# A change to a kernel

A Trainium2 kernel in raw Bass. Each change is traced through the code before it is run; then its result is given, and at the end why.

## The inputs

From the reference program:

~~~python
D_MODEL = 2048
BATCH = 1
SEQ = 256
DEPTH = 1
GRID_W = 64
CTX_LEN = 256
EPS = 1e-6
A_WIDTH = D_MODEL // 2
A_HEAD = 64
A_HEADS = A_WIDTH // A_HEAD
A_DECAY_RANK = 64
A_ICLR_RANK = 64
A_LN_EPS = 64e-5
B_WIDTH = D_MODEL // 2
B_HEADS = 4
B_KEY = B_WIDTH // 2
B_DK = B_KEY // B_HEADS
B_DV = B_WIDTH // B_HEADS
B_GATE_RANK = 16
B_GATE_NORM = 16.0
B_CHUNK = 64
IN_SIZES = (3 * A_WIDTH, A_WIDTH, 2 * A_DECAY_RANK, 2 * A_ICLR_RANK,
            B_KEY, B_KEY, B_WIDTH, B_WIDTH, 2 * B_GATE_RANK, D_MODEL, D_MODEL)
P_IN = 3 * A_WIDTH + A_WIDTH + 2 * A_DECAY_RANK + 2 * A_ICLR_RANK + 2 * B_KEY + 2 * B_WIDTH + 2 * B_GATE_RANK + 2 * D_MODEL
_first_inputs = first_inputs
_narrow_inputs = first_inputs
DEPTH_2 = 2
HEAD_DIM = 128
ROPE_THETA = 10000.0
NORM_EPS = 1e-6
A_HEADS_2 = 8
A_WIDTH_2 = A_HEADS_2 * HEAD_DIM
DIL_CONFIGS = ((128, 1), (512, 4), (2048, 16))
B_VDIM = 2 * HEAD_DIM
B_WIDTH_2 = B_HEADS * B_VDIM
Q_BLOCK = 128
C_HEADS = D_MODEL // HEAD_DIM
def setup_inputs(seed=0):
    out = dict(first_inputs(seed))
    for name, value in second_inputs(seed + 1).items():
        if name != "x":
            out[name + "_2"] = value
    return out
def setup_inputs(seed=0):
    import zlib
    import numpy as np
    out = dict(_drawn_inputs(seed))
    spreads = {}
    factors = {'norm_ab_2': 4.393, 'subln_ab_2': 8.0, 'norm_c_2': 8.0, 'final_norm_2': 2.84}
    for name, (base, spread) in spreads.items():
        noise = np.random.default_rng([zlib.crc32(name.encode()), seed]).standard_normal(out[name].shape)
        drawn = base * np.exp(spread * noise) if base else spread * noise
        out[name] = __import__('jax').numpy.asarray(drawn.astype(out[name].dtype))
    for name, factor in factors.items():
        out[name] = (out[name] * factor).astype(out[name].dtype)
    return out
~~~

## The kernel

This version passes the check below. Parts that the changes do not touch are left out, as marked.

~~~python
import itertools
import math
from contextlib import ExitStack
import concourse.bass as bass
from concourse import mybir
F32 = mybir.dt.float32
F32R = mybir.dt.float32r
ALU = mybir.AluOpType
ACT = mybir.ActivationFunctionType
AX = mybir.AxisListType
P = 128
T = 256
# ... lines 13 to 17 left out
C = 64
# ... lines 19 to 38 left out
NARROW = 32
# ... lines 40 to 61 left out
def build(nc, stream, narrow, xT, par, pair_par, gk_w, consts, consts2, outT):
    ctx = ExitStack()
    with ctx:
        def sb(name, cols, dt=F32, parts=P):
            return ctx.enter_context(nc.sbuf_tensor(name, [parts, cols], dt))
# ... lines 67 to 81 left out
        ps = ctx.enter_context(nc.psum_tensor("ps", [P, 8, 512], F32))
# ... lines 83 to 86 left out
            def wait(self, eng, value):
                eng.wait_ge(self.sem, value + self.base)
# ... lines 89 to 125 left out
        def split_hi(act, slot, s):
# ... lines 127 to 135 left out
            nc.scalar.activation(high, raw[slot], ACT.Copy).then_inc(hi_done, 1)
# ... lines 137 to 155 left out
        def parts_copy(act, held, bank):
            return nc.scalar.activation(held, ps[:, bank, T:], ACT.Copy)
        def parts_sum(dve, held, bank):
            return nc.vector.tensor_tensor(ps[:, bank, 0:T], ps[:, bank, 0:T], held, ALU.add)
        def mm_wide(pe, slot, s, bank, hl, k0, first, last, tile_ready=None):
# ... lines 161 to 173 left out
        both = slice(0, 2)
# ... lines 175 to 334 left out
        def act_row(act, q):
# ... lines 336 to 338 left out
            nc.scalar.activation(row[:, q % 2, :], ps[:, 1 - q % 2, 0:P], ACT.Copy).then_inc(s_row, 1)
# ... lines 340 to 367 left out
        def act_narrow(act, n):
            act.wait_ge(nraw_in[n], 16)
            nc.scalar.activation(nhi[:, n, 0:NW], nraw[n], ACT.Copy).then_inc(nhi_done, 1)
        def act_mod(act):
# ... lines 372 to 378 left out
            nc.scalar.activation(part, ps[:, 7, :], ACT.Copy).then_inc(s_part, 1)
# ... lines 380 to 423 left out
        def pe_lora(pe, kt):
# ... lines 425 to 430 left out
            cols = slice(NARROW * k, NARROW * k + P)
            nc.tensor.matmul(ps[:, 4, :], nhi[:, half, cols], ahi[:, :, kt, :], **ends[0])
            nc.tensor.matmul(ps[:, 4, :], nhi[:, half, cols], alo[:, :, kt, :], start=False, stop=False)
            ins = nc.tensor.matmul(ps[:, 4, :], nlo[:, half, cols], ahi[:, :, kt, :], **ends[1])
# ... lines 435 to 444 left out
        def act_lora(act):
# ... lines 446 to 452 left out
            nc.scalar.activation(LWA[:, 1, :], ps[:, 3, :], ACT.Copy).then_inc(s_lcp, 1)
# ... lines 454 to 458 left out
            for n in range(2):
                split_lo(pool, 2 * n, 2 * n)
                split_lo(pool, 2 * n + 1, 2 * n + 1)
                pool_narrow(pool, n)
        place = [0]
        def area(cols):
            a = place[0]
            place[0] += cols
            assert place[0] <= WORK, place[0]
            return W[:, a:a + cols]
        YA = area(KT // 2 * T).rearrange("p (k t) -> p k t", t=T)
        dd = "p (d t) -> p d t"
        turns = [area(1024).rearrange(dd, d=2) for _ in range(2)]
        halves = [area(512) for _ in range(2)]
        KA = area(1024).rearrange(dd, d=2)
        assert place[0] == KEYS_AT
        BE = area(1024).rearrange(dd, d=2)
        MB = area(1024).rearrange(dd, d=2)
        YY = area(1024).rearrange(dd, d=2)
        XT = area(1024).rearrange(dd, d=2)
        TA, CW = MB, YY
        YY5 = YY[:, 0, 0:T].rearrange("p (b t) -> p b t", b=2)
        MK = area(1024).rearrange(dd, d=2)
        BKR = area(1024)
        BKR5 = BKR.rearrange("p (h d b c t) -> p h b d c t", h=2, b=2, d=2, c=2)
        tok1 = area(1024)
        tok2 = area(1024)
        BT = tok1.rearrange("p (d c f) -> p d c f", d=2, c=4)
        KTK = tok2.rearrange("p (d c f) -> p d c f", d=2, c=4)
        VT = area(512).rearrange("p (c f) -> p c f", c=4)
        assert place[0] == SUMS_AT
        RR, UU = area(P), area(P)
        SD = area(P).rearrange(dd, d=2)
        ST = area(256).rearrange("p (b d v) -> p b d v", b=2, d=2)
        decays = [area(16).rearrange("p (q d) -> p q d", d=2) for _ in range(2)]
        kck = area(1024)
        kc, kkn = kck[:, 0:512], kck[:, 512:]
        rc, vc = area(256), area(512)
        zt, zs, bon, bonp = area(256), area(256), area(256), area(256)
        pad0 = area(396)
        padk = pad0.rearrange("p (y x) -> p y x", y=6)
        padr = area(396).rearrange("p (y x) -> p y x", y=6)
        padc = area(258)
        params = [area(NPP) for _ in range(2)]
        hpar = area(8)
        ysum, ydev, ytmp, yrs = (tok2[:, T * n:T * n + T] for n in range(4))
        kst_ = small[:, 64:68]
        one = cns[:, CN["one"]].rearrange("p (d t) -> p d t", d=2)
        merge = cns[:, CN["merge"]].rearrange("p (l d t) -> p l d t", l=4, d=2)
        last = cns[:, CN["last"]].rearrange("p (d t) -> p d t", d=2)
        strict = cns[:, CN["strict"]].rearrange("p (d t) -> p d t", d=2)
        incl = cns[:, CN["incl"]].rearrange("p (d t) -> p d t", d=2)
        eye = cns[:, CN["eye"]]
        keep = cns[:, CN["keep"]]
        ORDER = ((4, 5, 6, 7, 0, 1, 2, 3), (7, 6, 5, 4, 3, 2, 1, 0))
        LEVELS = 5
        names = ("pst_in:16 hp:3 pad_k:2 pad_v:2 pad_r:1 conv_k:12 conv_v:12 conv_r:9 kk:1 kksq:1 "
                 "nrm_mm:1 lnn:1 rsn:1 kkn_ok:1 lora_mm:4 tw_ok:2 ta_ok:2 logw:1 cw:2 exps:2 ar_ok:4 dec_ok:3 "
                 "be1:1 be_ok:1 kd:1 kd2:1 ka_ok:1 rho_ok:1 bon1:1 bon_ok:1 zc:1 tz:1 z_ok:1 bonus_mm:1 bonp_ok:1 "
                 "prod_b:1 prod_a:1 prod_k:2 prod_q:2 ev_mb:2 ev_x1:2 ev_x:2 ev_mk:2 ev_q:2 "
                 "t_mm:10 xt_ev:10 y_mm:9 y_ev:9 x_mm:8 x_up:8 xtf_mm:1 xtf:2 "
                 "bt_mm:2 kt_mm:2 vt_mm:1 bt_ok:2 kt_ok:2 vt_ok:1 rhs_mm:8 rhs_ev:8 u_mm:8 u_ev:8 s_mm:7 st_ok:13 "
                 "kept:12 rho_mm:4 taken:7 out_mm:1 ys1:1 ys_ok:1 mean_mm:1 dev_ok:1 dsq:1 var_mm:1 lnv:1 rsv:1 y1:1 y2:1 pair_done:1 "
                 "kconst=3 pad_zero=3 headr=1 ksh:1 ksl:1 mh=7 ml=7 vh=7 ysq=7 bh:1 bl:1")
        R = counts("r", names, PAIRS)
        def pair_unit(j, n):
            return S_PAIR + j * U_PAIR + n
        def sp_pairs(sp):
            for i in range(PAIRS):
                if i < 2:
                    sp.dma_start(params[i], pair_par[i]).then_inc(R["pst_in"].sem, 16)
                for n in range(0 if i else 5, U_PAIR):
                    s = pair_unit(i, n)
                    sp.wait_ge(lo_done, s - RING + 1)
                    load_unit(sp, s % RING, U_BASE + s)
        def side(n):
            return slice(C * n, C * n + C)
        def quarter(n, d):
            return slice(C * n + H * d, C * n + H * d + H)
        def cell(h, a, b=0):
            o = (h * 4 + a * 2 + b) * C
            return slice(o, o + C)
        def chunk(c):
            return slice(C * c, C * c + C)
        H = C // 2
        def cell_x(d, h, a, e):
            o = (((h * 2 + a) * 2 + d) * 2 + e) * C
            return slice(o, o + C)
        def spaced(x, n):
            return x.rearrange("p (q g m) -> p q g m", g=16, m=1 << n)
        def halved(x, n, d):
            return x.rearrange("p (q two m) -> p q two m", two=2, m=1 << n)[:, :, d, :]
        def pieces(pe, s, out, sel, k0, per):
            high, low = parts_of(s)
            pe.wait_ge(lo_done, s + 1)
            for k in range(UK):
                mh, ml = ahi[:, sel, k0 + k, :], alo[:, sel, k0 + k, :]
                nc.tensor.matmul(out, high[:, k, :], mh, start=k0 + k == 0, stop=False)
                nc.tensor.matmul(out, high[:, k, :], ml, start=False, stop=False)
                ins = nc.tensor.matmul(out, low[:, k, :], mh, start=False, stop=k0 + k == KT - 1)
                if k == UK - 1:
                    ins.then_inc(unit_used, 1)
                if (k + 1) % per == 0:
                    yield
        def key_bank(j):
            return 1 if j else 5
        def proj(pe, j):
            def tile(n, out, sel, per):
                for u in range(2):
                    yield from pieces(pe, pair_unit(j, n + u), out, sel, UK * u, per)
            if j:
                R["pad_v"].wait(pe, 2 * j)
            else:
                pe.wait_ge(s_root, 1)
            yield from tile(0, ps[:, key_bank(j), :], both, 1)
            if j:
                R["bonp_ok"].wait(pe, j)
            yield from tile(2, ps[:, 0, 0:T], 0, 2)
            if j:
                R["pad_k"].wait(pe, 2 * j + 2)
            yield from tile(4, ps[:, 1, :], both, 1)
            R["lnn"].wait(pe, j + 1)
            yield from tile(6, ps[:, 0, 0:T], 0, 2)
        def gla_first(pe):
            R["pad_v"].wait(pe, 2 * PAIRS)
            for u in range(2):
                yield from pieces(pe, S_GLA + u, ps[:, 1, :], both, UK * u, 1)
            R["bonp_ok"].wait(pe, PAIRS)
            for n in range(2):
                for u in range(2):
                    yield from pieces(pe, S_GLA + 2 + 2 * n + u, ps[:, 0, T * n:T * n + T], 0, UK * u, 2)
            for u in range(2):
                yield from pieces(pe, S_GLA + 6 + u, ps[:, 2, :], both, UK * u, 1)
        def pe_lora_out(pe, j, a):
            for d in range(2):
                nc.tensor.matmul(ps[:, 6 + d, :], params[j % 2][side(d), PP_W2 + P * a:PP_W2 + P * a + P],
                                 LWA[side(d), a, :], start=True, stop=True).then_inc(R["lora_mm"].sem, 1)
        def head_sum(out, high, low):
            nc.tensor.matmul(out, headr, high, start=True, stop=False)
            return nc.tensor.matmul(out, headr, low, start=False, stop=True)
        def pe_knorm(pe, j):
            if not j:
                R["headr"].wait(pe, 1)
            R["ksl"].wait(pe, j + 1)
            R["pad_r"].wait(pe, j + 1)
            head_sum(ps[:, 0, :], key_hi, key_lo).then_inc(R["nrm_mm"].sem, 1)
        def both_ways(q):
            for d in range(2):
                c = ORDER[d][q]
                for h in range(2):
# ... lines 609 to 616 stand in the diff
            def fill(n):
                for _ in range(n):
                    next(feed, None)
            def square(left, right, bank):
                for d in range(2):
                    for c in range(8):
                        for h in range(2):
                            ins = nc.tensor.matmul(ps[side(c % 2), bank + h, cell(d, c // 4, c // 2 % 2)],
                                                   left[side(h), d, chunk(c)], right[side(h), d, chunk(c)],
                                                   start=True, stop=True)
                return ins
            def keys(h):
                for d in range(2):
                    for c in range(8):
                        ins = nc.tensor.matmul(ps[side(c % 2), 7, cell(d, c // 4, c // 2 % 2)],
                                               KA[side(h), d, chunk(c)], AL[side(h), d, chunk(c)], start=True, stop=True)
                ins.then_inc(R["prod_k"].sem, 1)
            def queries(h):
                for kind, vec in enumerate((BE, KA)):
                    for d in range(2):
                        for c in range(4):
                            o = ((d * 2 + kind) * 2 + c // 2) * C
                            ins = nc.tensor.matmul(ps[side(c % 2), 7, o:o + C], vec[side(h), d, chunk(c)],
                                                   RHO[side(h), d, chunk(c)], start=True, stop=True)
                ins.then_inc(R["prod_q"].sem, 1)
            def merged(lv, d):
                for h, a, e, b in cells():
                    o = (h * 2 + a) * H
                    ins = nc.tensor.matmul(ps[side(e), 2 + 2 * d + b, o:o + H], MB[side(b), d, cell(h, a, e)],
                                           halved(X[side(b), cell_x(d, h, a, e)], lv, d), start=True, stop=True)
                ins.then_inc(R["y_mm"].sem, 1)
            def merged_last():
                for h, a, e, b, d in itertools.product(range(2), repeat=5):
                    o, m, x = (h * 2 + a) * H, cell(h, a, e).start + H * (1 - d), cell_x(d, h, a, e).start + H * d
                    p = quarter(b, d)
                    ins = nc.tensor.matmul(ps[quarter(e, 1 - d), 2 + b, o:o + H], MB[p, d, m:m + H], X[p, x:x + H],
                                           start=True, stop=True)
                ins.then_inc(R["y_mm"].sem, 1)
            def grown(lv, d):
                for h, a, b, e in cells():
                    y = ((b * 2 + h) * 2 + a) * H
                    ins = nc.tensor.matmul(spaced(ps[side(b), 2 + 2 * d + e, :], lv)[:, :, h * 2 + a, :],
                                           XT[side(e), d, cell(h, a, b)],
                                           YY[side(e), d, y:y + H].rearrange("p (q m) -> p q m", m=1 << lv),
                                           start=True, stop=True)
                ins.then_inc(R["x_mm"].sem, 1)
            def grown_last():
                for h, a, b, e, d in itertools.product(range(2), repeat=5):
                    o, y = ((h * 2 + a) * 2 + b) * H, (h * 2 + a) * H
                    x = cell(h, a, b).start + H * (1 - d)
                    p = quarter(e, 1 - d)
                    ins = nc.tensor.matmul(ps[quarter(e, d), 4, o:o + H], YY5[p, b, y:y + H], XT[p, d, x:x + H],
                                           start=True, stop=True)
                ins.then_inc(R["xtf_mm"].sem, 1)
            def turn_tiles(lv):
                R["xt_ev"].wait(pe, i * 10 + 2 * lv - 2)
                if lv == 2 and i:
                    R["lnv"].wait(pe, i)
                for d, t, b in itertools.product(range(2), range(4), range(2)):
                    o, x = C * (4 * d + t), P * (t * 2 + d)
                    ins = nc.tensor.transpose(ps[:, (6, 0)[b], o:o + C], X[side(b), x:x + P], ident[side(b), side(b)])
# ... lines 678 to 690 left out
            def to_tokens(lv):
                if lv == 1:
                    turned(BE[:, 0, :]).then_inc(R["bt_mm"].sem, 1)
                elif lv == 2:
                    R["ev_mk"].wait(pe, i * 2 + 1)
                    turned(BE[:, 1, :]).then_inc(R["bt_mm"].sem, 1)
                elif lv == 3:
                    R["ev_mk"].wait(pe, i * 2 + 2)
                    turned(KA[:, 0, :]).then_inc(R["kt_mm"].sem, 1)
                elif lv == 4:
                    R["ev_q"].wait(pe, i * 2 + 1)
                    turned(KA[:, 1, :]).then_inc(R["kt_mm"].sem, 1)
                else:
                    R["ev_q"].wait(pe, i * 2 + 2)
                    R["conv_v"].wait(pe, i * 12 + 12)
                    turned(vc).then_inc(R["vt_mm"].sem, 1)
            def products(lv):
                if lv == 1:
                    R["bt_ok"].wait(pe, i * 2 + 1)
                    keys(0)
                elif lv == 2:
                    R["bt_ok"].wait(pe, i * 2 + 2)
                    keys(1)
                elif lv == 3:
                    R["kt_ok"].wait(pe, i * 2 + 1)
                    R["rho_ok"].wait(pe, i + 1)
                    queries(0)
                elif lv == 4:
                    R["kt_ok"].wait(pe, i * 2 + 2)
                    queries(1)
            R["be_ok"].wait(pe, i + 1)
            R["ar_ok"].wait(pe, i * 4 + 4)
            square(BE, AL, 2).then_inc(R["prod_b"].sem, 1)
            fill(1)
            square(AL, BE, 4).then_inc(R["prod_a"].sem, 1)
            fill(2)
            pe.addr_align(256, offset=100, max_nops=0)
            R["ka_ok"].wait(pe, i + 1)
            R["zc"].wait(pe, i + 1)
            if i:
                R["ml"].wait(pe, i)
                head_sum(ps[:, 0, 0:T], sum_hi, sum_lo).then_inc(R["mean_mm"].sem, 1)
            fill(2)
            R["ev_mb"].wait(pe, i * 2 + 2)
            for lv in range(1, LEVELS):
                for d in range(2):
                    if lv == 1:
                        R["ev_x"].wait(pe, i * 2 + d + 1)
                    else:
                        R["x_up"].wait(pe, i * 8 + (lv - 2) * 2 + d + 1)
                    merged(lv, d)
                if lv == 1:
                    turn(lv, 0)
                else:
                    turn_tiles(lv)
                fill(1)
                to_tokens(lv)
                if lv == 1:
                    turn(lv, 1)
                    if i:
                        R["dsq"].wait(pe, i)
                        head_sum(ps[:, 0, T:], sum_hi, sum_lo).then_inc(R["var_mm"].sem, 1)
                fill(1)
                R["xt_ev"].wait(pe, i * 10 + lv * 2)
                for d in range(2):
                    R["y_ev"].wait(pe, i * 9 + (lv - 1) * 2 + d + 1)
                    grown(lv, d)
                products(lv)
            fill(1)
            R["x_up"].wait(pe, i * 8 + 8)
            merged_last()
            turn_tiles(LEVELS)
            to_tokens(LEVELS)
            fill(2)
            R["xt_ev"].wait(pe, i * 10 + 10)
            R["bl"].wait(pe, i + 1)
            head_sum(ps[:, 0, 0:T], sum_hi, sum_lo).then_inc(R["bonus_mm"].sem, 1)
            R["y_ev"].wait(pe, i * 9 + 9)
            grown_last()
        def pe_scan(pe, i, feed):
            j = i + 1
            AL, RHO = turns[i % 2], halves[i % 2].rearrange(dd, d=2)
            def fill(n):
                for _ in range(n):
                    next(feed, None)
            def taken_in(q):
                for d, h, tile, b, a, e, cols in both_ways(q):
                    ins = nc.tensor.matmul(ps[side(e), 2 + h, 0:C], MK[side(b), d, cell(h, a, e)], VT[side(b), tile, side(h)],
                                           start=True, stop=q == 0, skip_group_check=True)
                return ins
            fills = FILL if j < PAIRS else FILL_LAST
            R["vt_ok"].wait(pe, i + 1)
            taken_in(0).then_inc(R["rhs_mm"].sem, 1)
            if j < PAIRS:
                R["hp"].wait(pe, j * 3 + 3)
                pe_lora_out(pe, j, 0)
            for q in range(8):
                old = ST[:, q % 2]
                if q:
                    R["taken"].wait(pe, i * 7 + q)
                    R["st_ok"].wait(pe, i * 13 + 2 * q - 1)
                    for d, h, tile, b, a, e, cols in both_ways(q):
                        ins = nc.tensor.matmul(ps[side(e), 2 + h, 0:C], AL[side(h), d, cols], old[side(h), d],
                                               start=False, stop=True, skip_group_check=True)
                    ins.then_inc(R["rhs_mm"].sem, 1)
                fill(fills[q][0])
                if q == 4 and j < PAIRS:
                    R["ta_ok"].wait(pe, j * 2 + 2)
                R["rhs_ev"].wait(pe, i * 8 + q + 1)
                if q == 0:
                    R["xtf"].wait(pe, i * 2 + 2)
                for d, h, tile, b, a, e, cols in both_ways(q):
                    ins = nc.tensor.matmul(ps[side(b), 2 + h, C:2 * C], XT[side(e), d, cell(h, a, b)], RR[side(e), side(h)],
                                           start=True, stop=True)
                ins.then_inc(R["u_mm"].sem, 1)
                if q >= 4:
                    for d, h, tile, b, a, e, cols in both_ways(q):
                        ins = nc.tensor.matmul(ps[side(h), 6 + d, cols], old[side(h), d], RHO[side(h), d, cols],
                                               start=q == 4, stop=False, skip_group_check=True)
                    ins.then_inc(R["rho_mm"].sem, 1)
                if q < 7:
# ... lines 812 to 817 stand in the diff
                    pe_lora_out(pe, j, 1)
                R["u_ev"].wait(pe, i * 8 + q + 1)
                if q < 7:
                    for d, h, tile, b, a, e, cols in both_ways(q):
# ... lines 822 to 833 stand in the diff
                        ins.then_inc(R["out_mm"].sem, 1)
                if q == 2 and j < PAIRS:
                    pe_knorm(pe, j)
                fill(fills[q][2])
        def pe_pairs(pe, first):
            for _ in range(2):
                next(first)
            R["hp"].wait(pe, 3)
            pe.wait_ge(s_lcp, 1)
            pe_lora_out(pe, 0, 0)
            for _ in range(4):
                next(first)
            pe.wait_ge(s_lcp, 2)
            R["tw_ok"].wait(pe, 2)
            pe_lora_out(pe, 0, 1)
            for _ in range(14):
                next(first)
            pe_knorm(pe, 0)
            for _ in first:
                pass
            for i in range(PAIRS):
                feed = proj(pe, i + 1) if i + 1 < PAIRS else gla_first(pe)
                pe_inverse(pe, i, feed)
                pe_scan(pe, i, feed)
            return feed
        def image(bank):
            return ps[:, bank, 0:T].rearrange("p (y x) -> p y x", y=4)
        def act_hi(act, j, n):
            s = pair_unit(j, n)
            split_hi(act, s % RING, s)
        def act_tanh_w(act, j):
            if j:
                R["xtf"].wait(act, j * 2)
            for d in range(2):
                R["lora_mm"].wait(act, j * 4 + d + 1)
                nc.scalar.activation(turns[j % 2][:, d, :], ps[:, 6 + d, :], ACT.Tanh, bias=hpar[:, d:d + 1],
                                     scale=0.5).then_inc(R["tw_ok"].sem, 1)
        def act_tanh_a(act, j):
            for d in range(2):
                R["lora_mm"].wait(act, j * 4 + 2 + d + 1)
                nc.scalar.activation(TA[:, d, :], ps[:, 6 + d, :], ACT.Tanh, bias=hpar[:, 2 + d:3 + d],
                                     scale=0.5).then_inc(R["ta_ok"].sem, 1)
        def act_pad_k(act, j):
            act.wait_ge(unit_used, pair_unit(j, 2))
            if j:
                R["conv_v"].wait(act, j * 12)
            nc.scalar.activation(padk[:, 1:5, 1:65], image(key_bank(j)), ACT.Copy).then_inc(R["pad_k"].sem, 1)
            nc.scalar.activation(padc[:, 1:257], ps[:, key_bank(j), T:], ACT.Copy).then_inc(R["pad_k"].sem, 1)
        def act_pad_r(act, j):
            act.wait_ge(unit_used, pair_unit(j, 4))
            if j:
                R["conv_r"].wait(act, j * 9)
            nc.scalar.activation(padr[:, 1:5, 1:65], image(0), ACT.Copy).then_inc(R["pad_r"].sem, 1)
        def act_pad_v(act, j):
            act.wait_ge(unit_used, pair_unit(j, 6))
            R["conv_k"].wait(act, j * 12 + 12)
            nc.scalar.activation(padk[:, 1:5, 1:65], image(1), ACT.Copy).then_inc(R["pad_v"].sem, 1)
            nc.scalar.activation(padc[:, 1:257], ps[:, 1, T:], ACT.Copy).then_inc(R["pad_v"].sem, 1)
        def act_exp_neg(act, j):
            R["cw"].wait(act, j * 2 + 2)
            if j:
                R["kt_mm"].wait(act, 2 * j)
# ... lines 896 to 899 left out
        def act_ksq(act, j):
# ... lines 901 to 905 left out
            nc.scalar.activation(key_hi, halves[j % 2], ACT.Copy).then_inc(R["ksh"].sem, 1)
        def act_ysum(act, i):
            R["out_mm"].wait(act, i + 1)
            nc.scalar.activation(ysum, ps[:, 6, 0:T], ACT.Copy).then_inc(R["ys1"].sem, 1)
# ... lines 910 to 918 left out
        def act_var_ln(act, i, bank=0):
# ... lines 920 to 924 left out
        def act_inverse(act, i):
            def turned(lv, n):
                R["t_mm"].wait(act, i * 10 + (lv - 1) * 2 + n + 1)
                if lv == 1:
                    nc.scalar.activation(XT[:, n, :], ps[:, 6, :], ACT.Copy).then_inc(R["xt_ev"].sem, 1)
                else:
                    out = XT.rearrange("p d (c b t) -> p (d c) b t", b=2, t=C)[:, :, n, :]
                    nc.scalar.activation(out, ps[:, (6, 0)[n], :].rearrange("p (c t) -> p c t", t=C), ACT.Copy)\
                        .then_inc(R["xt_ev"].sem, 1)
            def token_beta(d):
                R["bt_mm"].wait(act, i * 2 + d + 1)
                nc.scalar.activation(tok1[:, 512 * d:512 * d + 512], ps[:, 7, :], ACT.Copy).then_inc(R["bt_ok"].sem, 1)
            def token_key(d):
                R["kt_mm"].wait(act, i * 2 + d + 1)
                nc.scalar.activation(tok2[:, 512 * d:512 * d + 512], ps[:, 7, :], ACT.Copy).then_inc(R["kt_ok"].sem, 1)
# ... lines 940 to 942 left out
            R["z_ok"].wait(act, i)
            nc.scalar.activation(zt, ps[:, 0, 0:T], ACT.Copy).then_inc(R["zc"].sem, 1)
            if i:
                R["ys_ok"].wait(act, i)
                nc.scalar.activation(sum_hi, ysum, ACT.Copy).then_inc(R["mh"].sem, 1)
                act_hi(act, i + 1, 3)
                R["dev_ok"].wait(act, i)
                nc.scalar.activation(sum_hi, ydev, ACT.Square, scale=0.125).then_inc(R["vh"].sem, 1)
            else:
                R["ev_x"].wait(act, 2)
                act_hi(act, 1, 1)
                act_hi(act, 1, 2)
            turned(1, 0)
            turned(1, 1)
            token_beta(0)
            if i:
                act_var_ln(act, i - 1)
                act_var_exp(act, i - 1)
            else:
                act_hi(act, 1, 3)
            turned(2, 0)
            turned(2, 1)
            R["bon_ok"].wait(act, i + 1)
            nc.scalar.activation(sum_hi, bon, ACT.Copy).then_inc(R["bh"].sem, 1)
            token_beta(1)
            turned(3, 0)
            turned(3, 1)
            R["pair_done"].wait(act, i)
            if 1 <= i < PAIRS - 1:
                act.dma_start(params[(i + 1) % 2], pair_par[i + 1]).then_inc(R["pst_in"].sem, 16)
            if i == PAIRS - 1:
                R["ar_ok"].wait(act, 4 * PAIRS)
                R["kd2"].wait(act, PAIRS)
                act.dma_start(gkw_all[0:32, :], gk_w.rearrange("r d n -> r (d n)")).then_inc(G["gw_in"].sem, 16)
            token_key(0)
            act_hi(act, i + 1, 4)
            turned(4, 0)
            turned(4, 1)
            token_key(1)
            R["zc"].wait(act, i + 1)
            nc.scalar.activation(zs, zt, ACT.Tanh, scale=0.5).then_inc(R["tz"].sem, 1)
            turned(5, 0)
            R["vt_mm"].wait(act, i + 1)
            nc.scalar.activation(VT, ps[:, 7, :].rearrange("p (c f) -> p c f", c=4), ACT.Copy).then_inc(R["vt_ok"].sem, 1)
            turned(5, 1)
        def act_scan(act, i):
            j = i + 1
            def rhs(q):
                R["rhs_mm"].wait(act, i * 8 + q + 1)
                nc.scalar.activation(RR.rearrange("p (h v) -> p h v", h=2), ps[:, 2:4, 0:C], ACT.Copy)\
                    .then_inc(R["rhs_ev"].sem, 1)
                if 0 < q < 7:
                    kept(q)
            def kept(q):
                R["st_ok"].wait(act, i * 13 + 2 * q - 1)
                for d in range(2):
                    nc.scalar.activation(SD[:, d, :], ST[:, q % 2, d, :], ACT.Copy, scale=decays[i % 2][:, q, d:d + 1])\
                        .then_inc(R["kept"].sem, 1)
            def solved(q):
                R["u_mm"].wait(act, i * 8 + q + 1)
                nc.scalar.activation(UU.rearrange("p (h v) -> p h v", h=2), ps[:, 2:4, C:2 * C], ACT.Copy)\
                    .then_inc(R["u_ev"].sem, 1)
            if j == PAIRS:
                for q in range(8):
                    rhs(q)
                    solved(q)
                    if q % 2 == 0:
                        act_hi(act, j, 5 + q // 2)
                return
            rhs(0)
            act_pad_k(act, j)
            solved(0)
            act_tanh_w(act, j)
            rhs(1)
            act_hi(act, j, 5)
            solved(1)
            act_tanh_a(act, j)
            rhs(2)
            act_ksq(act, j)
            solved(2)
            act_pad_r(act, j)
            act_hi(act, j, 6)
            rhs(3)
            act_norm_ln(act, j)
            solved(3)
            act_norm_exp(act, j)
            act_exp_neg(act, j)
            rhs(4)
            act_exp(act, j)
            solved(4)
            act_hi(act, j, 7)
            rhs(5)
            act_hi(act, j + 1, 0)
            solved(5)
            rhs(6)
            act_pad_v(act, j)
            solved(6)
            act_hi(act, j + 1, 1)
            rhs(7)
            act_hi(act, j + 1, 2)
            solved(7)
        def act_pairs(act):
            R["pad_zero"].wait(act, 3)
            act_pad_k(act, 0)
            act_tanh_w(act, 0)
            act_hi(act, 0, 5)
            nc.scalar.activation(LG[:, :], ps[0:32, 4, :], ACT.Copy).then_inc(s_lcp, 1)
            act_exp_neg(act, 0)
            act_tanh_a(act, 0)
            act_exp(act, 0)
            act_hi(act, 0, 6)
            act_pad_r(act, 0)
            act_hi(act, 0, 7)
            act.wait_ge(s_masks, 16)
            nc.scalar.activation(headr, headw, ACT.Copy).then_inc(R["headr"].sem, 1)
            act_ksq(act, 0)
            R["kconst"].wait(act, 3)
            act_norm_ln(act, 0)
            act_norm_exp(act, 0)
            act_hi(act, 1, 0)
            act_pad_v(act, 0)
# ... lines 1064 to 1132 left out
        def dve_conv_v(dve, j):
            if j:
                R["vt_mm"].wait(dve, j)
# ... lines 1136 to 1147 left out
        def dve_beta(dve, j):
            R["kkn_ok"].wait(dve, j + 1)
            R["ta_ok"].wait(dve, j * 2 + 2)
            if j:
                R["bt_mm"].wait(dve, 2 * j)
# ... lines 1153 to 1202 left out
        def dve_ydev(dve, i, bank=0):
# ... lines 1204 to 1222 left out
        def dve_inverse(dve, i, conv_v):
# ... lines 1224 to 1298 left out
            for d, rows in enumerate((last[:, 1, C - 1:C], last[:, 0, 0:1])):
                xt = halved(XT[:, d, :], LEVELS, 1 - d)
# ... lines 1301 to 1304 left out
        def dve_scan(dve, i):
# ... lines 1306 to 1308 left out
            def state(q):
                R["s_mm"].wait(dve, i * 7 + q + 1)
                if q == 0:
                    nc.vector.tensor_tensor(ST[:, 1], ps[:, 4:6, 0:C],
                                            decays[i % 2][:, 0, :].unsqueeze(2).broadcast_to([P, 2, C]), ALU.mult)\
                        .then_inc(R["st_ok"].sem, 1)
                else:
                    R["kept"].wait(dve, i * 12 + 2 * q)
                    for d in range(2):
                        nc.vector.scalar_tensor_tensor(ST[:, (q + 1) % 2, d, :], ps[:, 4 + d, 0:C],
                                                       decays[i % 2][:, q, d:d + 1], SD[:, d, :], ALU.mult, ALU.add)\
                            .then_inc(R["st_ok"].sem, 1)
# ... lines 1321 to 1405 left out
        names = ("gw_in=16 gw_ok:2 gk_mm:2 vf_ok:2 gabs:2 gexp:1 gln:1 gl1:2 gl2:1 gc:2 dif:2 eq:1 ekn:1 eks:1 dec:2 "
                 "qd_ok:1 ki_ok:1 ks_ok:1 att_mm:1 at_ok:2 vt_mm:1 vt_ok:1 kst_mm:1 kst_ok:1 ds_mm:4 "
                 "suf:4 st_ok:8 o_step:3 o_mm:1 tz:2 z_ok:2 sq:1 ms_mm:1 lns:1 rs:1 y1:2 head_done:1 const=6")
# ... lines 1409 to 1422 left out
        def y_high(act, n):
            k = Y_PARTS[n]
            nc.scalar.activation(ahi[:, 1, k, :], y16[:, k, :], ACT.Copy).then_inc(M["yhi"].sem, 1)
# ... lines 1426 to 1450 left out
        def pe_gla(pe, feed):
            for i in range(GH):
# ... lines 1453 to 1459 left out
                else:
# ... lines 1461 to 1463 left out
                    G["st_ok"].wait(pe, 8 * i)
# ... lines 1465 to 1485 left out
                ins.then_inc(G["vt_mm"].sem, 1)
# ... lines 1487 to 1494 left out
                G["vt_ok"].wait(pe, i + 1)
# ... lines 1496 to 1499 left out
                for m in range(2):
                    for d in range(2):
                        for c in range(2):
                            o = m * T + P * c
                            nc.tensor.matmul(ps[:, 0, o:o + P], VTG[:, c, m * P:m * P + P], AT[:, d, c],
                                             start=m == 0 and d == 0 and c == 0, stop=False, skip_group_check=True)
# ... lines 1506 to 1511 left out
                def addition(q):
                    if q >= 5:
                        G["st_ok"].wait(pe, i * 8 + 2 * (q - 4))
# ... lines 1515 to 1522 left out
                for q in range(4, 8):
                    if q < 6:
                        addition(q + 1)
                    G["st_ok"].wait(pe, i * 8 + 2 * (q - 3))
                    for d in range(2):
                        c = ORDER[d][q]
                        for m in range(2):
                            o = m * T + C * c
                            ins = nc.tensor.matmul(ps[:, 0, o:o + C], SG[:, q % 2, d, m * P:m * P + P],
                                                   QD[:, d, C * c:C * c + C], start=False, stop=q == 7 and d == 1,
                                                   skip_group_check=True)
# ... lines 1534 to 1542 left out
        def act_gla(act):
            for i in range(GH):
# ... lines 1545 to 1548 left out
                def values(n):
                    act.wait_ge(unit_used, S_GLA + i * U_GLA + (2, 10)[n])
                    if i:
                        G["vt_mm"].wait(act, i)
                    nc.scalar.activation(VF[:, 512 * n:512 * n + 512], ps[:, (1, 3)[n], :], ACT.Copy).then_inc(G["vf_ok"].sem, 1)
# ... lines 1554 to 1598 left out
                G["vt_mm"].wait(act, i + 1)
                nc.scalar.activation(VTG.rearrange("p c f -> p (c f)"), ps[:, 5:7, :].rearrange("p b n -> p (b n)"),
                                     ACT.Copy).then_inc(G["vt_ok"].sem, 1)
                G["kst_mm"].wait(act, i + 1)
                nc.scalar.activation(KST.rearrange("p d c f -> p (d c f)"), ps[:, 2:4, :].rearrange("p b n -> p (b n)"),
                                     ACT.Copy).then_inc(G["kst_ok"].sem, 1)
# ... lines 1605 to 1629 left out
        def dve_gla(dve):
# ... lines 1631 to 1635 left out
            for i in range(GH):
# ... lines 1637 to 1693 left out
                for q in range(3, 7):
# ... lines 1695 to 1697 left out
                    for d in range(2):
# ... lines 1699 to 1701 left out
                        if q == 3:
                            nc.vector.tensor_copy(new, add).then_inc(G["st_ok"].sem, 1)
                        else:
                            G["st_ok"].wait(dve, i * 8 + 2 * (q - 4) + d + 1)
                            nc.vector.scalar_tensor_tensor(new, SG[:, q % 2, d, :], DEC[:, d, c:c + 1], add,
                                                           ALU.mult, ALU.add).then_inc(G["st_ok"].sem, 1)
# ... lines 1708 to 1737 left out
        def varea(cols):
            a = vplace[0]
            vplace[0] += cols
            assert vplace[0] <= 5648, vplace[0]
            return V[:, a:a + cols]
# ... lines 1743 to 1747 left out
        def pe_merge(pe):
            G["z_ok"].wait(pe, 2 * GH)
            G["st_ok"].wait(pe, GH * 8)
# ... lines 1751 to 1767 left out
        def act_merge(act):
            with act.Fori(0, KT // 2) as i:
# ... lines 1770 to 1772 left out
                for n in range(2):
# ... lines 1774 to 1790 left out
                    nc.scalar.activation(mhi[:, bass.ds(2 * i + n, 1), :].rearrange("p a t -> p (a t)"), mx[:, n, :],
                                         ACT.Copy).then_inc(M["mhi"].sem, 1)
# ... lines 1793 to 1860 left out
        S = {}
# ... lines 1862 to 1983 left out
        def darea(cols):
            a = dplace[0]
            dplace[0] += cols
            assert dplace[0] <= 8192, dplace[0]
            return VD[:, a:a + cols]
# ... lines 1989 to 2079 left out
        def head_phase(name, base, heads, maskname, y0, out, ready, scale, pe_between, residual):
            A = counts(name, ("copy:4 part:4 rot:4 t2:2 t1:2 qk:2 s_mm sm mx nm p rc pn pt_mm pt_ok vf vt_mm vt_ok o_mm zs tz "
                                                 "zz y yhi done xr"), heads)
            mask = cns2[:, CN2[maskname]]
            def pe_(pe):
# ... lines 2085 to 2088 left out
                def body(i, more):
# ... lines 2090 to 2093 left out
                    nc.tensor.matmul(ps[:, 3, P:3 * P], qk[:, P:T], qk[:, T:], start=True, stop=True)\
                        .then_inc(A["s_mm"].sem, 1)
# ... lines 2096 to 2100 left out
                    ins.then_inc(A["vt_mm"].sem, 1)
# ... lines 2102 to 2107 left out
                    A["vt_ok"].wait(pe, i + 1)
# ... lines 2109 to 2122 left out
            def act_(act):
                with act.Fori(0, heads) as i:
# ... lines 2125 to 2127 left out
                    for b in range(2):
# ... lines 2129 to 2132 left out
                        for h in range(2):
                            nc.scalar.activation(ps[64 * h:64 * h + 64, b, T:], ps[64 - 64 * h:128 - 64 * h, b, 0:T], ACT.Copy)\
# ... lines 2135 to 2148 left out
                    A["vt_mm"].wait(act, i + 1)
                    nc.scalar.activation(vt.rearrange("p c f -> p (c f)"), ps[:, 5, 0:T], ACT.Copy).then_inc(A["vt_ok"].sem, 1)
                    A["pt_mm"].wait(act, i + 1)
                    nc.scalar.activation(pt, ps[:, 4, 0:3 * P], ACT.Copy).then_inc(A["pt_ok"].sem, 1)
# ... lines 2153 to 2156 left out
                    nc.scalar.activation(ahi[:, 1, bass.ds(i + y0, 1), :].rearrange("p a t -> p (a t)"), yv, ACT.Copy)\
                        .then_inc(A["yhi"].sem, 1)
                    hi(9, 10)
            def dve_(dve):
                def body(i, first=False):
# ... lines 2162 to 2180 left out
                    A["s_mm"].wait(dve, i + 1)
# ... lines 2182 to 2231 left out
        def diff_phase(name, base, heads, y0, scale):
            names = ("copy:8 part:8 rot:8 t2:4 t1:4 qk:4 s_mm:2 sm:2 mx:4 nm:4 p:4 rc:1 rl:1 pn:4 pd:2 pt_mm:1 pt_ok:1 vf:1 vt_mm:1 "
                     "vt_ok:1 o_mm:1 zs:1 tz:1 zz:1 sq:1 ms_mm:1 lns:1 rs:1 y1:1 y2:2 yhi:1 done:1")
# ... lines 2235 to 2239 left out
            def pe_(pe):
                def unit(i, k, k0):
                    mm_wide(pe, (base + k) % RING, i * U_DIFF + (base + k), 0, acts[:, :, 0], k0, k0 == 0, k0 > 0)
                def body(i, more):
# ... lines 2244 to 2254 left out
                    for b in range(2):
                        q, k = qk2[:, 0, b * T:b * T + T], qk2[:, 1, b * T:b * T + T]
                        nc.tensor.matmul(ps[:, 4 + b, 0:P], q[:, 0:P], k[:, 0:P], start=True, stop=True)
                        nc.tensor.matmul(ps[:, 4 + b, P:3 * P], q[:, P:], k, start=True, stop=True)\
                            .then_inc(B["s_mm"].sem, 1)
# ... lines 2260 to 2266 left out
                    ins.then_inc(B["vt_mm"].sem, 1)
# ... lines 2268 to 2273 left out
                    B["vt_ok"].wait(pe, i + 1)
# ... lines 2275 to 2294 left out
            def act_(act):
                with act.Fori(0, heads) as i:
# ... lines 2297 to 2299 left out
                    def turned(n):
# ... lines 2301 to 2304 left out
                        for h in range(2):
                            nc.scalar.activation(ps[64 * h:64 * h + 64, n, T:], ps[64 - 64 * h:128 - 64 * h, n, 0:T], ACT.Copy)\
# ... lines 2307 to 2331 left out
                    B["vt_mm"].wait(act, i + 1)
                    nc.scalar.activation(vt2.rearrange("p c f -> p (c f)"), ps[:, 7, :], ACT.Copy)\
                        .then_inc(B["vt_ok"].sem, 1)
# ... lines 2335 to 2337 left out
                    nc.scalar.activation(pt, ps[:, 6, 0:3 * P], ACT.Copy).then_inc(B["pt_ok"].sem, 1)
# ... lines 2339 to 2352 left out
                    nc.scalar.activation(ahi[:, 1, bass.ds(2 * i + y0, 2), :].rearrange("p a t -> p (a t)"), yv2, ACT.Copy)\
                        .then_inc(B["yhi"].sem, 1)
                    hi(18)
            def dve_(dve):
                with dve.Fori(0, heads) as i:
# ... lines 2358 to 2369 left out
                    for b in range(2):
                        B["s_mm"].wait(dve, 2 * i + b + 1)
# ... lines 2372 to 2531 left out
    earlier = np.where(back == 0, s < t, s > t)
# ... lines 2533 to 2629 left out
~~~

## The check

Each version is built for the chip and then run in the instruction-level simulator with its race detector on. The run must end, and the outputs must be finite and agree with the reference within bounds. A version can fail by a data race, a semaphore race, a deadlock, NaN or inf, wrong values, a read of memory that it has not written, or a refusal by the build. The simulator fills memory that was never written with NaN and refuses most reads of bytes that still belong to an earlier tile.

## Change 1, to the kernel above

~~~diff
--- before.py
+++ after.py
@@ -609,8 +609,8 @@
                     yield d, h, c // 2, c % 2, c // 4, c // 2 % 2, chunk(c)
         def cells():
             return itertools.product(range(2), range(2), range(2), range(2))
-        FILL = ((2, 1, 1),) * 7 + ((2, 2, 0),)
-        FILL_LAST = ((1, 1, 0),) * 8
+        FILL = ((2, 0, 2),) * 7 + ((2, 2, 0),)
+        FILL_LAST = ((1, 0, 1),) * 8
         def pe_inverse(pe, i, feed):
             AL, RHO = turns[i % 2], halves[i % 2].rearrange(dd, d=2)
             X = turns[1 - i % 2].rearrange("p d t -> p (d t)")
@@ -812,6 +812,13 @@
                     for d, h, tile, b, a, e, cols in both_ways(q):
                         nc.tensor.matmul(ps[side(h), 4 + d, 0:C], KTK[side(b), d, tile, side(h)], VT[side(b), tile, side(h)],
                                          start=True, stop=False, skip_group_check=True)
+                    R["u_mm"].wait(pe, i * 8 + q + 1)
+                    taken_in(q + 1).then_inc(R["taken"].sem, 1)
+                if q >= 4:
+                    R["rho_mm"].wait(pe, i * 4 + q - 3)
+                    for d, h, tile, b, a, e, cols in both_ways(q):
+                        nc.tensor.matmul(ps[side(h), 6 + d, cols], VT[side(b), tile, side(h)], BKR5[side(b), h, 1, d, tile],
+                                         start=False, stop=False, skip_group_check=True)
                 fill(fills[q][1])
                 if q == 1 and j < PAIRS:
                     R["tw_ok"].wait(pe, j * 2 + 2)
@@ -822,12 +829,8 @@
                         ins = nc.tensor.matmul(ps[side(h), 4 + d, 0:C], BT[side(b), d, tile, side(h)], UU[side(b), side(h)],
                                                start=False, stop=True, skip_group_check=True)
                     ins.then_inc(R["s_mm"].sem, 1)
-                    taken_in(q + 1).then_inc(R["taken"].sem, 1)
                 if q >= 4:
-                    R["rho_mm"].wait(pe, i * 4 + q - 3)
                     for d, h, tile, b, a, e, cols in both_ways(q):
-                        nc.tensor.matmul(ps[side(h), 6 + d, cols], VT[side(b), tile, side(h)], BKR5[side(b), h, 1, d, tile],
-                                         start=False, stop=False, skip_group_check=True)
                         ins = nc.tensor.matmul(ps[side(h), 6 + d, cols], UU[side(b), side(h)], BKR5[side(b), h, 0, d, tile],
                                                start=False, stop=q == 7, skip_group_check=True)
                     if q == 7:
~~~

### Trace

1. The diff, hunk by hunk.
 - Hunk 1: `FILL` rows become `(2, 0, 2)`, `FILL_LAST` rows `(1, 0, 1)`. One projection step per q moves behind the `u_ev` wait.
 - Hunk 2: after the `KTK` matmuls, PE waits `u_mm` and issues `taken_in(q + 1)` into banks 2 and 3, columns 0:64, incrementing `taken`. For q >= 4 it waits `rho_mm` and issues the `VT` x `BKR5` matmuls into banks 6 and 7.
 - Hunk 3: removes those two groups from behind the `R["u_ev"]` wait.

2. Do the fill totals hold? Old rows sum 2+1+1 = 4, new 2+0+2 = 4; last pair 2 and 2. With KT = 16 and UK = 8, a `both` tile has 16 steps and a half tile 8, so `proj` has 48. `pe_inverse` supplies 1+2+2+4*2+1+2 = 16, leaving 32 for the scan: 7*4+4 = 32. The totals agree.

3. Can the later step starve a waiter? `pe_knorm` at q = 2 waits `pad_r`, which needs units 2 and 3 finished, 8 scan steps. Steps before it are now 4+4+2 = 10 (11 earlier), so it is fed. Step 9 enters tile 4 and waits `pad_k` 2j+2; `act_pad_k` follows `rhs(0)` and needs only tile 0, done in the inverse. Tile 4 ends at step 24, the end of q = 5, and `act_pad_v` comes after `rhs(6)`. Tile 6 waits `lnn`, issued after `rhs(3)`. Unit 7 begins at step 29 in q = 7, and its `act_hi` comes after `solved(4)`. In the last pair, unit 5 of GLA starts later than its `act_hi`. No cycle appears.

4. Do the moved waits on PE's own semaphores complete? `u_mm` reaches i*8+q+1 from the matmul group just above; `rho_mm` reaches i*4+q-3 from the group in the same iteration (q = 4: 4i+1; q = 7: 4i+4). Both are incremented by earlier PE instructions.

5. Are the q >= 4 matmuls sound in banks 6 and 7? At q = 4 the `RHO` group uses `start=q == 4`, then `VT` x `BKR5` adds with start=False, then `UU` adds. Only the order of addends changes. The tanh reader of 6 and 7 is closed by the `ta_ok` wait at q = 4, and `act_ysum` waits `out_mm`, given at q = 7. `VT` and `BKR5` do not depend on `u_ev`.

6. Is the early `taken_in` safe on its data? It overwrites columns 0:64 of banks 2 and 3, read by ACT in `rhs(q)`; PE already passed `R["rhs_ev"].wait(pe, i * 8 + q + 1)`. So the bytes of columns 0:64 are free. Its start=True clears written-bits over the whole bank in those quadrants, including the `u` columns 64:128, but the data there stays, and the next `u` matmul starts afresh. The values are right.

7. Is the bank free? `solved(q)` on ACT does `R["u_mm"].wait(act, i * 8 + q + 1)` and then reads `ps[:, 2:4, C:2 * C]`, all 128 partitions of banks 2 and 3. PE now does `R["u_mm"].wait(pe, i * 8 + q + 1)`, the same value, then writes `ps[side(e), 2 + h, 0:C]`. At q = 0, chunks are c = 4 (e = 0) and c = 7 (e = 1), so both halves of both banks are written. No quadrant is disjoint. Trip q = 3 (c = 7, 4) has e = 1 and 0, again both; q = 6 (c = 2, 1) has e = 1 and 0.

8. What orders the ACT read against the PE write? The read's own increment is `u_ev`, and PE's `u_ev` wait now stands after `taken_in`. Both start from one event, `u_mm`. Disjoint columns do not help: the Trainium skill's page on PSUM says a TensorE write and a ScalarE read in one bank and quadrant at once raise a collision, columns notwithstanding, and asks for semaphores by bank x quadrant. In the code before, `taken_in` followed the `u_ev` wait, which closed exactly this.

9. Do the other moved accesses meet a reader? DVE `state(q)` reads banks 4 and 5 after `s_mm`, untouched by the moves. Projection steps use banks 0 and 1 under unchanged waits. Nothing else opens.

10. Weighing: synchronization counts and arithmetic survive; the one fault is the unordered pair in banks 2 and 3, met at q = 0 of the first pair and repeated for q < 7. The forecast is a PSUM bank conflict between PE's `taken_in` and ACT's `solved`. The doubt left is whether the detector counts disjoint columns of one bank.

Verdict before the run: it fails with a data race (chance of passing: 14 in 100).

### Result

The version failed with a data race.

~~~text
PsumBankConflict: PSUM bank conflict (core 0): PE WRITE(ps) and the earlier Activation READ(ps) both use PSUM bank 2, partitions 0-31, and nothing orders them: the earlier instruction is Activation instruction #114 and engine PE is only synchronized with Activation instructions through #111.
Prior Instruction I-1359 : ACT Activation wait:S[r_u_mm]>=2 out=[dt.float32@W_set+14976:[[20000, 128], [1, 128]]] in=[dt.float32@ps_set+1088:[[4096, 128], [512, 2], [1, 64]], 0, 1, 0] func=ActivationFunctionType.Copy  update:S[r_u_ev]++1
Current Instruction I-9037 :  PE Matmult wait:S[r_u_mm]>=2 out=[dt.float32@ps_set+1024:[[4096, 64], [1, 64]]] in=[dt.float32@W_set+1294592:[[20000, 64], [1, 64]], dt.float32@W_set+1290368:[[20000, 64], [1, 64]]] start_tensor_calc=True stop_tensor_calc=False tile_size=(64, 64) tile_position=(64, 0) 
~~~

## Trying a fix

Steps 7 and 8 found it: Activation #114 is `solved(0)`, reading columns 64:128 of bank 2 (offset 1088), and the PE write at 1024 is `taken_in(1)`. Both wait only `r_u_mm` for 2, while PE has ordered Activation through #111. `taken_in` must again follow the `u_ev` wait.

~~~diff
--- before.py
+++ after.py
@@ -813,6 +813,4 @@
                         nc.tensor.matmul(ps[side(h), 4 + d, 0:C], KTK[side(b), d, tile, side(h)], VT[side(b), tile, side(h)],
                                          start=True, stop=False, skip_group_check=True)
-                    R["u_mm"].wait(pe, i * 8 + q + 1)
-                    taken_in(q + 1).then_inc(R["taken"].sem, 1)
                 if q >= 4:
                     R["rho_mm"].wait(pe, i * 4 + q - 3)
@@ -830,4 +828,5 @@
                                                start=False, stop=True, skip_group_check=True)
                     ins.then_inc(R["s_mm"].sem, 1)
+                    taken_in(q + 1).then_inc(R["taken"].sem, 1)
                 if q >= 4:
                     for d, h, tile, b, a, e, cols in both_ways(q):
~~~

The `u_ev` wait again puts every `solved(q)` read before `taken_in(q + 1)` writes banks 2 and 3. `taken` still rises 7 times per pair. The early `VT` x `BKR5` group keeps its `rho_mm` wait and precedes the `UU` additions in banks 6 and 7; the total of `FILL` stays 32. The remaining risk is a left-out wait that counts on the projection step now issued later, or a rounding change from the new addend order; both look small. Chance of passing: 90 in 100.

The patched version passed the check.

The pass confirms that `taken_in` behind the `u_ev` wait is ordered, a cure on a version not run on a chip. It gives up the overlap of `taken_in` with `solved`; the early `VT` x `BKR5` group and later fills stay, neither tested alone. The forecast's "rounding change from the new addend order" is false: each element still receives `RHO`, `VT`, `UU` in that order.

## Why change 1 failed

The deciding rule is in the checker's message and on the Trainium skill's PSUM page: accesses are kept apart by bank and quadrant, not by address. Before the change, `R["u_ev"].wait` stood ahead of `taken_in` and put the end of the read first. A chip is exposed too: by that page an overlap raises `PSUM_COLLISION` and mostly corrupts the read (not run).

The trace in hindsight. The forecast was right, and for the real cause; step 8 decided it. The message's wait for 2, where q = 0 of the first pair gives 1 before `self.base` is added, rests on a base set in left-out lines. The reading as q = 0 is still sound: `tile_position=(64, 0)` fits chunk 5 (b = 1, e = 0), the first matmul of `taken_in(1)`, while `taken_in(2)` begins with chunk 6 (b = 0, e = 1).

Step 7 is false in "At q = 0, chunks are c = 4 (e = 0) and c = 7 (e = 1)". The call is `taken_in(q + 1)`, so the chunks are 5 (e = 0) and 6 (e = 1). Likewise "q = 3 (c = 7, 4)" should be 0 and 3, and "q = 6 (c = 2, 1)" should be 3 and 0. Each pair still covers both halves, so the conclusion stands.

Step 5 is false in "Only the order of addends changes": before and after, each element of banks 6 and 7 receives `RHO`, then `VT` x `BKR5`, then `UU`. Only the issue order across `d` and `h` changes, so the values stand. Step 1 is too broad in "One projection step per q": the q = 7 row of `FILL` stays `(2, 2, 0)`, so only in the last pair does a step move at q = 7. Step 3 is false in "needs only tile 0": `act_pad_k` also waits `conv_v` for j*12. PE waits for that same count in `to_tokens(LEVELS)` before the scan, so the conclusion stands.

The doubt in step 10 is settled: disjoint columns of one bank count. The fill totals in steps 2 and 3 recount correctly, though KT = 16 and UK = 8 rest on left-out constants, and the patched version, which keeps the new fill rows, passed.

To carry over. When a matmul group is moved ahead of a wait on another engine's evacuation, check whether that evacuation reads the same PSUM bank in the same 32-partition quadrant, whatever the columns; a wait on the matmul that fed the reader does not order the reader's end.
